# A change to a kernel

A Trainium2 kernel in raw Bass. Each change is traced through the code before it is run; then its result is given, and at the end why.

## The inputs

From the reference program:

~~~python
D_MODEL = 1024
BATCH = 1
SEQ = 1024
DEPTH = 1
HEAD_DIM = 64
NSA_HEADS = 4
NSA_KV_HEADS = 1
NSA_GROUP = NSA_HEADS // NSA_KV_HEADS
CMP_BLOCK = 32
CMP_STRIDE = 16
SEL_BLOCK = 32
SEL_TOPK = 4
WINDOW = 512
FORCE_SCORE = 1.0e4
S5_WIDTH = 256
S5_GROUP = 16
S5_GROUPS = S5_WIDTH // S5_GROUP
S5_STATE = 64
SB_HEADS = 4
D_FF = 2048
CONV_WIDTH = 3
Q_BLOCK = 128
NORM_EPS = 1e-6
NEG_INF = -1e30
N_BRANCHES = 3
NSA_Q = NSA_HEADS * HEAD_DIM
NSA_KV = NSA_KV_HEADS * HEAD_DIM
SB_WIDTH = SB_HEADS * HEAD_DIM
OFF_NSA_Q = 0
OFF_CMP = OFF_NSA_Q + NSA_Q
OFF_SEL = OFF_CMP + 2 * NSA_KV
OFF_WIN = OFF_SEL + 2 * NSA_KV
OFF_NSA_G = OFF_WIN + 2 * NSA_KV
OFF_S5 = OFF_NSA_G + NSA_HEADS * 3
OFF_SB = OFF_S5 + S5_WIDTH
OFF_MG = OFF_SB + 3 * SB_WIDTH
IN_COLS = OFF_MG + N_BRANCHES * D_MODEL
kernel_name = 'hybrid_nsa_s5_stickbreak_convffn'
~~~

The reference program's inputs, by name, type and shape:

~~~text
x: float32 [1, 1024, 1024]
norm_mix: float32 [1, 1024]
w_in: float32 [1, 1024, 4748]
nsa_q_gain: float32 [1, 64]
nsa_k_gain: float32 [1, 3, 64]
cmp_pe: float32 [1, 32, 64]
cmp_wk: float32 [1, 1, 32, 64, 64]
cmp_wv: float32 [1, 1, 32, 64, 64]
s5_a_re: float32 [1, 16, 64]
s5_a_im: float32 [1, 16, 64]
s5_log_dt: float32 [1, 16]
s5_b_re: float32 [1, 16, 64, 16]
s5_b_im: float32 [1, 16, 64, 16]
s5_c_re: float32 [1, 16, 16, 64]
s5_c_im: float32 [1, 16, 16, 64]
s5_d: float32 [1, 16, 16]
s5_w_glu: float32 [1, 256, 256]
w_br_nsa: float32 [1, 256, 1024]
w_br_s5: float32 [1, 256, 1024]
w_br_sb: float32 [1, 256, 1024]
w_out: float32 [1, 1024, 1024]
norm_ffn: float32 [1, 1024]
w_up: float32 [1, 1024, 4096]
conv_w: float32 [1, 3, 4096]
conv_b: float32 [1, 4096]
w_down: float32 [1, 2048, 1024]
~~~

## The kernel

This version passes the check below. Parts that the changes do not touch are left out, as marked.

~~~python
from contextlib import ExitStack
import concourse.bass as bass
from concourse import mybir
F32 = mybir.dt.float32
F32R = mybir.dt.float32r
BF16 = mybir.dt.bfloat16
I32 = mybir.dt.int32
ALU = mybir.AluOpType
ACT = mybir.ActivationFunctionType
AX = mybir.AxisListType
P = 128
D = 1024
L = 1024
KC = D // P
TB = L // P
HALF = 512
HD = 64
NH = 4
N_CMP = (L - 32) // 16 + 1
# ... lines 20 to 23 left out
EPS = 1e-6
NEG = -1e30
# ... lines 26 to 36 left out
PANELS = [("col", OFF_S5), ("col", OFF_S5 + P)]
# ... lines 38 to 47 left out
P_NSAMERGE = len(PANELS)
# ... lines 49 to 57 left out
def merge_panel(q):
    if q < 8:
        return P_S5MERGE + q if q < 4 else P_NSAPROJ + 5 + q - 4
    return (P_SBMERGE if q < 16 else P_NSAMERGE) + q % 8
def program(nc, x, norm_mix, w_in, nsa_q_gain, nsa_k_gain, cmp_pe, cmp_wk, cmp_wv,
# ... lines 63 to 65 left out
    with ctx:
        def sb(name, shape, dt=F32, at=ctx):
            return at.enter_context(nc.sbuf_tensor(name, shape, dt))
        def sem(name):
            return ctx.enter_context(nc.semaphore(name))
        ps = ctx.enter_context(nc.psum_tensor("ps", [P, 8, HALF], F32))
        hTh = sb("hTh", [P, KC, L], F32R)
        plain = ExitStack()
# ... lines 74 to 78 left out
        wl = sb("wl", [P, 2, SLOT], F32R)
        zero1 = sb("zero1", [P, 1])
        ident = sb("ident", [P, P])
# ... lines 82 to 88 stand in the diff
        sel_a = sb("sel_a", [P, TB, N_SEL], BF16)
        gain1 = sb("gain1", [P, KC])
        gain2 = sb("gain2", [P, KC])
        minus_gain2 = sb("minus_gain2", [P, KC])
        qgain = sb("qgain", [P, HD])
        kgain = sb("kgain", [P, 3, HD])
        peT = sb("peT", [P, 32])
        convw = sb("convw", [P, 3, 32])
        convb = sb("convb", [P, 32])
        rowss = sb("rowss", [P, 3, TB])
# ... lines 99 to 110 stand in the diff
        branch = ExitStack()
        br_h = sb("br_h", [P, 2, L], F32R, at=branch)
# ... lines 113 to 118 stand in the diff
        conv = sb("conv", [P, 2, 2, L], at=ffn)
        plain = ExitStack()
        hxh32 = sb("hxh32", [P, 12, HALF], at=plain)
        plain.close()
        hxh = sb("hxh", [P, 12, HALF], F32R, at=ffn)
        plain = ExitStack()
# ... lines 125 to 137 left out
        xn = [arena1[:, 1024 * i:1024 * (i + 1)] for i in range(6)]
# ... lines 139 to 184 left out
        STEPS = []
# ... lines 186 to 202 left out
        SB_FILLS = [(q, k) for q in range(4) for k in (range(10) if q == 0 else (0, 1, 2, 3, 8, 4, 5, 6, 7, 9))]
        def sb_fills(j):
# ... lines 205 to 208 left out
            rest = SB_FILLS[8:]
            n, w, i = len(rest), NJ - FILL0 - 8, j - FILL0 - 8
            return rest[n * i // w:n * (i + 1) // w]
        qT = arena1[:, 0:4096].rearrange("p (n h q) -> p n h q", n=TB, h=NH)
        kselT = arena1[:, 4096:5120]
        kwinT = arena1[:, 5120:6144]
# ... lines 215 to 220 stand in the diff
        kcmpT, vcmp = a3(3072, 64), a3(3136, 64)
        NB = NH * N_CMP
        pcmp = arena2[:, 0:4 * NB].rearrange("p (n h c) -> p n h c", n=4, h=NH)
# ... lines 224 to 247 left out
        def S(name):
            if name not in sems:
                sems[name] = sem(name)
            return sems[name]
# ... lines 252 to 266 left out
        for kind, arg in PANELS:
            n += n_prod(kind, arg)
            prod_after.append(n)
        def prod_before(p):
            return prod_after[p - 1] if p else 0
        landed, per_slot = [], [0, 0]
        for p, (kind, arg) in enumerate(PANELS):
# ... lines 274 to 279 stand in the diff
        def blocks(br, n):
            return list(range(max(0, n - 4), n + 1)) if br == "win" else list(range(n + 1))
        ROWS, PIECES = [], []
        for n in range(TB):
            for br in ("win", "sel"):
# ... lines 285 to 289 left out
        NPC = len(PIECES)
# ... lines 291 to 298 left out
        FILLS = 100
        fills = [("fill", k) for k in range(FILLS)]
# ... lines 301 to 308 left out
        F = lambda a, b=None: fills[a:a + 1 if b is None else b]
        PLAN = [("cmp", 0)] + F(0) + [("cmp", 1)] + F(1) + [("cmp", 2)] + F(2) + [("cmp", 3)] + F(3)
        PLAN += [("q", n) for n in range(4)] + F(4) + [("q", 4), ("q", 5)] + F(5) + [("q", 6), ("q", 7)] + F(6)
        PLAN += [("kt", 0)] + F(7, 10) + [("cs", 0)] + F(10) + [("cs", 1)] + F(11) + [("cs", 2)] + F(12) + [("cs", 3)]
        PLAN += F(13) + [("half", 0), ("soft", 0)] + F(14, 22) + [("split", 0)] + F(22, 37)
# ... lines 314 to 321 stand in the diff
                PLAN.append(("scale", ROW_END[i - LAG_SCALE]))
            if 0 <= i - LAG_T < NPC:
# ... lines 324 to 329 stand in the diff
                PLAN.append(("pv", i - LAG_PV))
            if i - LAG_OUT in N_END:
                PLAN.append(("o", N_END[i - LAG_OUT]))
# ... lines 333 to 338 stand in the diff
            return g if g < 8 else 4 + g % 4
        UP_LEFT = ["a11", "a12", "s1", "n2", "s4", "s3", "a22"]
        DN_LEFT = ["a12", "a11", "s1", "n2", "s4", "s3", "a22"]
# ... lines 342 to 390 left out
        for n, piece in enumerate(LOADS):
# ... lines 392 to 402 left out
        def landed_block(eng, piece):
            eng.wait_ge(S(f"landed{RAW_SLOT[piece]}"), RAW_COUNT[piece])
# ... lines 405 to 436 left out
        def _(eng):
            def load_x(tiles):
                for t in tiles:
                    eng.dma_start(merged[:, t, :], x[0, t * P:(t + 1) * P, :]).then_inc(S(f"landed{t}"), 16)
# ... lines 441 to 481 left out
            for p, (kind, arg) in enumerate(PANELS):
# ... lines 483 to 531 left out
                    eng.wait_ge(S("s5_y_ps"), 4)
                    load(wglu.rearrange("p (k n) -> p k n", k=2), s5_w_glu[0].rearrange("(k p) n -> p k n", p=P), "wglu_in")
                if p == P_NSAPROJ + 2:
# ... lines 535 to 540 stand in the diff
                    load_v(0)
                    load_v(1)
                if p - 2 in V_AFTER:
# ... lines 544 to 551 left out
            def load_block(piece):
                j, name = piece
                if piece in RAW_AFTER:
                    eng.wait_ge(S("fw_split"), RAW_AFTER[piece])
                if j == "dn":
                    kind, *at = DN_RIGHT[name // 8]
                    rows = slice(name % 8 * P, (name % 8 + 1) * P)
# ... lines 559 to 568 left out
                eng.dma_start(dst, src).then_inc(S(f"landed{RAW_SLOT[piece]}"), 16)
# ... lines 570 to 581 left out
            for hf in range(2):
                eng.dma_start(x2_dram[hf * HALF:(hf + 1) * HALF, :].rearrange("(t p) d -> p t d", p=P),
                              merged[:, 4 * hf:4 * hf + 4, :]).then_inc(S("x2_saved"), 16)
# ... lines 585 to 613 left out
        def _(eng):
            seq = [0]
            def then(ins):
                seq[0] += 1
                ins.then_inc(S("pool_seq"), 1)
                eng.wait_ge(S("pool_seq"), seq[0])
            def select(out_, pattern, op, fill, base, mult):
                then(eng.affine_select(out=out_, in_=out_, pattern=pattern, compare_op=op, fill=fill,
                                       base=base, channel_multiplier=mult))
# ... lines 623 to 630 left out
            def split(p, n, s_in, v_in, s_hi, s_lo):
# ... lines 632 to 636 left out
                eng.tensor_tensor(wl[:, p, 0:n], raw[:, p, 0:n], wh[:, p, 0:n].bitcast(F32),
                                  ALU.subtract).then_inc(s_lo, 1)
# ... lines 639 to 645 left out
            split_panel(0)
            split_panel(1)
            then(eng.memset(strict_mask[:, :], 0.0))
# ... lines 649 to 656 stand in the diff
            select(cmp_ok[:, :], [[-16, N_CMP]], ALU.is_ge, 0.0, -31, 1)
            then(eng.memset(sel_m[:, :, :], 1.0))
            select(sel_m[:, :, :], [[P, TB], [-32, N_SEL]], ALU.is_ge, 0.0, -32, 1)
            then(eng.memset(sel_m[:, :, 0:1], 0.0))
            then(eng.memset(sel_a[:, :, :], 0.0))
            select(sel_a[:, :, :], [[P, TB], [-32, N_SEL]], ALU.is_ge, FORCE, -32, 1)
# ... lines 663 to 674 stand in the diff
                          allow_small_or_imprecise_dtypes=True))
            then(eng.iota(kwinT[64:65, :], pattern=[[1, L]], base=0, channel_multiplier=0,
                          allow_small_or_imprecise_dtypes=True))
            then(eng.memset(kselT[96:P, :], 1.0))
            select(kselT[96:P, :], [[1, L]], ALU.is_ge, 0.0, 0, -32)
# ... lines 680 to 691 left out
            eng.memset(zero1[:, :], 0.0).then_inc(S("nsa_consts"), 1)
            eng.wait_ge(S("nsa_consts"), 1)
# ... lines 694 to 747 left out
        def _(eng):
            mm = eng.matmul
# ... lines 750 to 753 left out
            def norm_transposes(tag, hf, groups=range(KC)):
                eng.wait_ge(S("ident_ready"), 1)
                for c in groups:
                    g = hf * KC + c
                    if tag == "n2" and 8 <= g < 12:
                        eng.wait_ge(S("x2_part"), TB + g - 3)
                    elif tag == "n2" and g >= 4:
                        eng.wait_ge(S("n2lo"), 2 * g - 14 if g >= 8 else g - 3)
                    elif g >= 8:
                        eng.wait_ge(S(tag + "lo"), g - 3)
                    elif tag == "n2":
# ... lines 765 to 771 stand in the diff
            def panel_ready(p):
                eng.wait_ge(S("w_split"), p + 1)
            def col_half(p, hf, bank, part=None, low=None):
                s = p % 2
                for kc in range(KC) if part is None else (2 * part, 2 * part + 1):
# ... lines 777 to 803 left out
            def merge_piece(q, piece):
# ... lines 805 to 807 left out
                if piece < 2:
                    panel_ready(p)
                    eng.wait_ge(S("th_done"), 2 * (q - 1) + piece + 1)
                    if q == 16 and piece == 0:
                        eng.wait_ge(S("th_done"), 32)
                    if q == 16 and piece == 1:
                        eng.wait_ge(S("pT_read"), NPC)
# ... lines 815 to 818 left out
            def branch_half(q, hf):
# ... lines 820 to 829 left out
                elif q == 16:
                    eng.wait_ge(S("br_read"), 32)
                    eng.wait_ge(S("on_read"), TB)
# ... lines 833 to 846 left out
                ins.then_inc(S("cT_ps"), 1)
            def tile_transposes(hf, groups):
# ... lines 849 to 855 stand in the diff
                            eng.wait_ge(S("n1lo"), g - 3)
                        ins = eng.transpose(ps[:, n_bank(g), k * P:(k + 1) * P],
                                            xn[t % 6][:, c * P:(c + 1) * P], ident[:, :])
# ... lines 859 to 879 left out
            def lag_kernels():
                eng.wait_ge(S("e_ready"), 1)
                eng.wait_ge(S("main_free"), 9)
                for i in range(8):
                    for ri in range(2):
                        ins = mm(ps[:, 0, 32 * i:32 * i + 32], e_pow[ri][:, i, :, :].rearrange("p m c -> p (m c)"),
                                 cT[ri][:, 32 * i:32 * i + 32], start=i == 0 and ri == 0, stop=ri == 1,
                                 skip_group_check=True)
# ... lines 888 to 921 left out
            def s5_lags():
                eng.wait_ge(S("toep_in"), 16 * S5_CHUNK)
                eng.wait_ge(S("v_read"), 2)
                for b in range(4):
                    for k in range(4):
                        g = 2 * (b // 2 * 4 + k) + b % 2
                        mm(ps[:, 4 + b, k * P:(k + 1) * P], u_grp[:, g, :], toep[:, g, :], start=k == 0, stop=False,
                           skip_group_check=True)
# ... lines 930 to 973 left out
            def sb_z(j):
                g, h2, n, kb, nb, first = STEPS[2 * j]
                diag = kb + nb == n + 1
# ... lines 977 to 985 left out
                if diag:
                    for e in range(2):
                        ins = mm(ps[:, e, HALF - P:HALF], ident16[:, :], strict_mask[:, :], start=False, stop=True,
                                 skip_group_check=True)
# ... lines 990 to 999 left out
            def sb_pv(j):
                g, h2, n, kb, nb, first = STEPS[2 * j]
# ... lines 1002 to 1120 left out
            def x_free(i):
                if i < 2:
                    eng.wait_ge(S("cs_read"), 2)
                elif i - 2 in (4, 9):
                    eng.wait_ge(S("mk_read"), 1 + (i - 2) // 9)
# ... lines 1126 to 1129 left out
            for op in PLAN:
# ... lines 1131 to 1133 left out
                elif kind == "cmp":
# ... lines 1135 to 1138 left out
                    for l in range(8 * n, 8 * n + 8):
                        for b in range(2):
                            r = slice(64 * b, 64 * b + 64)
                            ins = mm(ps[0:N_CMP, 2 + b, 0:HD], cmp_in[r, l, :], cmp_w[r, l, :], start=l == 0, stop=l == 31,
                                     skip_group_check=True)
                            if l == 31:
                                ins.then_inc(S("cmp_done"), 1)
                elif kind == "kt":
                    eng.wait_ge(S("kcmp_normed"), 1)
                    eng.transpose(ps[0:HD, 2, 0:N_CMP], kcn, ident[0:N_CMP, 0:N_CMP]).then_inc(S("kcmpT_ps"), 1)
# ... lines 1149 to 1155 left out
                elif kind == "cs":
                    if n == 0:
                        eng.wait_ge(S("nsa_consts"), 1)
# ... lines 1159 to 1186 left out
                elif kind == "mk":
# ... lines 1188 to 1190 left out
                    for m in range(4):
                        ins = mm(ps[96:P, 4 + i % 2, m * P:(m + 1) * P], mbias[:, m, :], ident[:, :],
                                 start=True, stop=True, skip_group_check=True)
                    ins.then_inc(S("mk_fill"), 1)
# ... lines 1195 to 1201 stand in the diff
                        eng.wait_ge(S("pcT_read"), 8)
                        eng.wait_ge(S("cs_read"), 4)
# ... lines 1204 to 1211 stand in the diff
                    if diag:
                        ins = mm(ps[:, bank, w - P:w], ident16[:, :], diag_mask[:, :], start=False, stop=True,
                                 skip_group_check=True)
                    ins.then_inc(S("sc_fill"), 1)
                elif kind == "tp":
                    row, kb, nb, off = PIECES[n]
                    eng.wait_ge(S("p_scaled"), row + 1)
# ... lines 1219 to 1226 left out
                elif kind == "pv":
                    row, kb, nb, off = PIECES[n]
                    m, br, h = ROWS[row][:3]
                    eng.wait_ge(S("pT_read"), n + 1)
                    if br == "win" and h == 1 and off == 0:
                        if m >= 2:
                            eng.wait_ge(S("on_read"), m - 1)
                        else:
                            eng.wait_ge(S("cmp_out"), TB)
                            eng.wait_ge(S("cs_read"), 4)
# ... lines 1237 to 1247 left out
            def out_tiles(g, i, tiles):
                p = P_OUT + 4 * g + i
                panel_ready(p)
                for tb in tiles:
                    if i == 0:
# ... lines 1253 to 1258 left out
                        else:
                            eng.wait_ge(S("p_exp"), NPC)
                            eng.wait_ge(S("on_read"), TB)
# ... lines 1262 to 1280 left out
            def up_product(j, i):
                n = AT[j, i]
                eng.wait_ge(S("fw_split"), W_COUNT["low", n])
                bank = up_bank(j, ("c21", "c11", "c12", "c21", "c12", "c21", "c21")[i])
# ... lines 1285 to 1346 left out
        def _(eng):
            seq = [0]
            def then(ins):
                seq[0] += 1
                ins.then_inc(S("act_seq"), 1)
                eng.wait_ge(S("act_seq"), seq[0])
            def norm_tiles(tag, source_ready, t0, t1):
                for tb in range(t0, t1 + 1):
                    if tb < t1:
                        source_ready(tb)
# ... lines 1357 to 1367 stand in the diff
                    eng.wait_ge(S(tag + "ps"), g + 1)
                    eng.activation(hTh[:, c, hf * HALF:(hf + 1) * HALF], ps[:, n_bank(g, tag), :], ACT.Copy,
                                   scale=gain[:, c:c + 1]).then_inc(S(tag + "hi"), 1)
            def panel_high(p):
# ... lines 1372 to 1375 left out
                eng.activation(wh[:, p % 2, 0:n], raw[:, p % 2, 0:n], ACT.Copy).then_inc(S("w_hi"), 1)
# ... lines 1377 to 1379 left out
            norm_tiles("n1", x_ready, 0, 4)
# ... lines 1381 to 1383 left out
            norm_tiles("n1", x_ready, 4, TB)
            norm_high("n1", gain1, 1)
            def evac(m):
# ... lines 1387 to 1394 left out
                eng.activation(dst, ps[:, m % 4, :], ACT.Copy, scale=SCALE if 4 <= m < 8 else 1.0).then_inc(S("main_free"), 1)
# ... lines 1396 to 1426 left out
            eng.activation(g_lag, ps[:, 0, 0:256], ACT.Copy).then_inc(S("lag_read"), 1)
            for b in range(4):
                eng.wait_ge(S("wst_ps"), b + 1)
                eng.activation(w_in_st[:, b // 2, b % 2 * 4:b % 2 * 4 + 4, :].rearrange("p i n -> p (i n)"),
                               ps[:, 4 + b, :], ACT.Copy).then_inc(S("wst_read"), 1)
# ... lines 1432 to 1437 left out
            def merge_gate(q, hf):
# ... lines 1439 to 1443 left out
                elif q > 8:
                    eng.wait_ge(S("merge_done"), 2 * (q - 9) + hf + 1)
# ... lines 1446 to 1463 left out
            for j in range(NJ + 2):
# ... lines 1465 to 1477 left out
                if j in (S5_GLU + 1, S5_GLU + 3):
                    for hf in range(2):
# ... lines 1480 to 1495 stand in the diff
                    merge_gate(fill_piece(n)[0], fill_piece(n)[1] // 4)
                elif kind == "q" and n % 2:
# ... lines 1498 to 1501 left out
                elif kind == "split":
                    eng.wait_ge(S("prod"), prod_after[merge_panel(7)])
                    eng.wait_ge(S("o_read"), 4)
                    for k in range(2):
                        eng.activation(br_h[:, k, :], mixT[:, k, :], ACT.Copy).then_inc(S("mix_hi"), 1)
# ... lines 1507 to 1512 left out
                elif kind == "pc":
                    eng.wait_ge(S("pc_fill"), n + 1)
                    if n >= 2:
                        eng.wait_ge(S("pvc_done"), n - 1)
# ... lines 1517 to 1522 stand in the diff
                    if end >= 4:
                        eng.wait_ge(S("pT_ps"), end - 3)
                    else:
                        eng.wait_ge(S("pvc_done"), TB)
                        eng.wait_ge(S("mk_fill"), 2)
                    for i in range(NPC):
                        row, kb, nb, off = PIECES[i]
# ... lines 1530 to 1534 left out
                elif kind == "tp":
# ... lines 1536 to 1542 left out
                    eng.activation(pT_slot(n % 4, nb), src, ACT.Copy).then_inc(S("pT_read"), 1)
            def mixed_high(j):
                eng.wait_ge(S("merge_done"), 16 + 2 * j + 2)
                dst = first_h[:, j, :] if j < 3 else hTh[:, j, :]
                eng.activation(dst, merged[:, j, :], ACT.Copy, scale=0.5).then_inc(S("mT_hi"), 1)
# ... lines 1548 to 1555 left out
            def weight_high(n):
# ... lines 1557 to 1567 left out
                eng.activation(whf[:, w_slot(n)], raw_piece(n), ACT.Copy).then_inc(S("fw_hi"), 1)
# ... lines 1569 to 1583 left out
            def copy_x(j, i):
# ... lines 1585 to 1588 left out
                eng.activation(x_copy[:, :], ps[:, up_bank(j, "c21"), :], ACT.Copy).then_inc(S("up_copied"), 1)
# ... lines 1590 to 1593 left out
            def dn_high(f):
# ... lines 1595 to 1610 left out
                eng.activation(high, src, ACT.Copy).then_inc(S("dn_hi_x"), 1)
# ... lines 1612 to 1618 left out
            x2_ready = lambda tb: eng.wait_ge(S("x2_part"), TB + tb + 1)
            norm_tiles("n2", x2_ready, 0, 4)
# ... lines 1621 to 1623 left out
            norm_tiles("n2", x2_ready, 4, 6)
            norm_high("n2", gain2, 0, range(4, KC))
            norm_tiles("n2", x2_ready, 6, TB)
# ... lines 1627 to 1634 left out
            for c in range(4):
                eng.wait_ge(S("n2lo"), 21 + c)
                eng.activation(hxh[:, 4 + c, :], hx32[:, 4 + c, :], ACT.Copy).then_inc(S("n2hi"), 1)
            weight_high(6)
            for c in range(4):
                eng.wait_ge(S("n2lo"), 25 + c)
                eng.activation(hxh[:, c, :], hx32[:, c, :], ACT.Copy).then_inc(S("n2hi"), 1)
# ... lines 1642 to 1651 left out
            for c in range(4):
                eng.activation(hTh[:, c, T1], hxh32[:, 8 + c, :], ACT.Copy).then_inc(S("n2hi"), 1)
# ... lines 1654 to 1656 left out
            for c in range(4):
                eng.wait_ge(S("n2lo"), 37 + c)
                eng.activation(hxh[:, 8 + c, :], hx32[:, 8 + c, :], ACT.Copy).then_inc(S("n2hi"), 1)
# ... lines 1660 to 1681 left out
        def _(eng):
            seq = [0]
            tt, ts, stt = eng.tensor_tensor, eng.tensor_scalar, eng.scalar_tensor_tensor
            def then(ins):
                seq[0] += 1
                ins.then_inc(S("dve_seq"), 1)
                eng.wait_ge(S("dve_seq"), seq[0])
            def over(ap, shape):
                return ap.broadcast_to(shape)
            def norm_tiles(tag, t0, t1, before=lambda tb: None):
# ... lines 1692 to 1706 stand in the diff
                    t = slice(hf * HALF, (hf + 1) * HALF)
                    eng.wait_ge(S(tag + "hi"), g + 1)
                    stt(hTl[:, c, t], ps[:, n_bank(g, tag), :], gain[:, c:c + 1], hTh[:, c, t].bitcast(F32),
                        ALU.mult, ALU.subtract).then_inc(S(tag + "lo"), 1)
# ... lines 1711 to 1715 left out
            norm_tiles("n1", 0, 4)
            norm_low("n1", gain1, 0)
            norm_tiles("n1", 4, TB)
# ... lines 1719 to 1732 left out
            ts(sm(9), sm(10), TWO_PI / 4, None, ALU.add).then_inc(S("s5_angles"), 1)
# ... lines 1734 to 1830 left out
            ts(cT[1], ps[:, 0, 256:512], -1.0, None, ALU.mult).then_inc(S("cT_read"), 1)
            powers(e_pow, p_rev, b_bar, (ALU.subtract, ALU.add)).then_inc(S("e_ready"), 1)
# ... lines 1833 to 1850 left out
            powers(c_pow, p_nat, c_own, (ALU.add, ALU.subtract)).then_inc(S("c_pow"), 1)
# ... lines 1852 to 1907 left out
            def merge(q, halves=(0, 1)):
                p = merge_panel(q)
                th = th_s5 if q < 7 else th_nsa
                for hf in halves:
                    t = slice(hf * HALF, (hf + 1) * HALF)
# ... lines 1913 to 1918 stand in the diff
                        eng.wait_ge(S("br_read"), 2 * q + hf + 1)
                        tt(merged[:, q % 8, t], merged[:, q % 8, t], th[:, t], ALU.add
                           ).then_inc(S("merge_done"), 1)
            eng.wait_ge(S("consts"), 1)
            carries = [0]
            def sb_scan(c):
                g, h, n, kb, nb, first = STEPS[c]
# ... lines 1926 to 1935 left out
            def sb_weight(c):
                c0, e = c_left(c), c % 2
                eng.wait_ge(S("stick_done"), c + 1)
                if STEPS[c][3]:
                    carries[0] += 1
                    eng.tensor_copy(rowss[:, 0, e:e + 1], stick[e][:, c0:c0 + 1]).then_inc(S("carry"), 1)
# ... lines 1942 to 1991 left out
            sqk = sq_tmp[:, 0:1024].rearrange("p (t b d) -> p t b d", t=TB, b=2)
            eng.wait_ge(S("kv_read"), 2)
            then(tt(sqk, kvv, kvv, ALU.mult))
            then(eng.tensor_reduce(small[:, 32:48], sq_tmp[:, 0:1024].rearrange("p (a d) -> p a d", d=HD), AX.X, ALU.add))
# ... lines 1996 to 2003 stand in the diff
            then(tt(kvv, kvv, over(rk, (P, TB, 2, HD)), ALU.mult))
            tt(kvv, kvv, over(kgain[:, 1:3, :].unsqueeze(1), (P, TB, 2, HD)), ALU.mult).then_inc(S("k_normed"), 1)
            then(tt(qv, qv, over(small[:, 96:128].unsqueeze(2), (P, 32, HD)), ALU.mult))
            tt(qv, qv, over(qgain[:, :].unsqueeze(1), (P, 32, HD)), ALU.mult).then_inc(S("q_normed"), 1)
            for q in range(4, 6):
                merge(q)
            for b in range(4):
                eng.wait_ge(S("kT_ps"), b + 1)
                dst = kselT if b < 2 else kwinT
                eng.tensor_copy(dst[0:HD, (b % 2) * HALF:(b % 2 + 1) * HALF], ps[0:HD, 4 + b, :]
                                ).then_inc(S("kT_read"), 1)
            eng.wait_ge(S("cmp_done"), 1)
            eng.tensor_copy(kcn, ps[0:N_CMP, 2, 0:HD]).then_inc(S("cmp_read"), 1)
# ... lines 2017 to 2026 stand in the diff
            def compressed(hb):
                eng.wait_ge(S("nsa_consts"), 1)
                if hb:
                    eng.wait_ge(S("pc_fill"), 4)
                for i in range(2):
# ... lines 2032 to 2037 left out
                    ins.then_inc(S("cs_read"), 1)
                eng.wait_ge(S("cs_read"), 2 * hb + 2)
                pc3 = pcmp.rearrange("p n h c -> p (n h) c")
                then(eng.tensor_reduce(cmax, pc3, AX.X, ALU.max, negate=True))
                tt(pc3, pc3, over(cmax.unsqueeze(2), (P, 16, N_CMP)), ALU.add).then_inc(S("pc_sub"), 1)
            def select_blocks(hb):
# ... lines 2044 to 2070 left out
                ts(mbias, imp, -NEG, None, ALU.mult).then_inc(S("mask_ready"), 1)
            def row_max(i):
                row, kb, nb, off = PIECES[i]
# ... lines 2074 to 2077 left out
                eng.wait_ge(S("sc_fill"), i + 1)
# ... lines 2079 to 2085 left out
            def scale_row(row):
                m, br, h, end = ROWS[row]
# ... lines 2088 to 2095 left out
                first = end - (PIECES[end][3] > 0)
                p = prow(first, PIECES[end][3] + PIECES[end][2])
                ts(p, p, c, None, ALU.mult).then_inc(S("p_scaled"), 1)
            for op in PLAN:
# ... lines 2100 to 2109 left out
                elif kind == "kt":
                    eng.wait_ge(S("kcmpT_ps"), 1)
                    eng.tensor_copy(kcmpT[0:HD, 0:N_CMP], ps[0:HD, 2, 0:N_CMP]).then_inc(S("kcmp_read"), 1)
# ... lines 2113 to 2121 left out
                elif kind == "mk":
                    eng.wait_ge(S("mk_fill"), n + 1)
                    for m in range(4):
# ... lines 2125 to 2130 stand in the diff
                    scale_row(n)
                elif kind == "o":
                    end = {m: i for i, m in N_END.items()}[n]
                    eng.wait_ge(S("pv_nsa"), PV_COUNT[end])
                    eng.wait_ge(S("cmp_out"), TB)
# ... lines 2136 to 2138 left out
            eng.wait_ge(S("on_read"), TB)
            eng.wait_ge(S("prod"), prod_after[P_SBMERGE + 7])
            for k in range(2):
                then(eng.tensor_copy(br_h[:, k, :], mixT[:, k, :]))
                tt(br_l[:, k, :], mixT[:, k, :], br_h[:, k, :].bitcast(F32), ALU.subtract).then_inc(S("br_ready"), 1)
            def mixed_low(j):
                eng.wait_ge(S("mT_hi"), j + 1)
                high, low = (first_h[:, j, :], first_l[:, j, :]) if j < 3 else (hTh[:, j, :], hTl[:, j, :])
                stt(low, merged[:, j, :], 0.5, high.bitcast(F32), ALU.mult, ALU.subtract).then_inc(S("mT_lo"), 1)
# ... lines 2148 to 2163 left out
            norm_tiles("n2", 0, 4, lambda tb: x2_part(1, tb + 2) if tb < 2 else None)
# ... lines 2165 to 2167 left out
            norm_tiles("n2", 4, 6)
# ... lines 2169 to 2171 left out
            norm_tiles("n2", 6, TB)
# ... lines 2173 to 2178 left out
            def taps(j, k):
# ... lines 2180 to 2184 left out
                stt(buf[:, 1:L], src[:, 0:L - 1], w(1), buf[:, 1:L], ALU.mult, ALU.add).then_inc(S("tap1"), 1)
                eng.wait_ge(S("tap1"), 2 * j + k + 1)
                stt(buf[:, 2:L], src[:, 0:L - 2], w(0), buf[:, 2:L], ALU.mult, ALU.add).then_inc(S("up_read"), 1)
# ... lines 2188 to 2195 left out
            def h_low(g, high):
                eng.wait_ge(S("n2hi"), high)
                stt(hTl[:, g % KC, T1], ps[:, n_bank(g), :], gain2[:, g % KC:g % KC + 1],
                    hTh[:, g % KC, T1].bitcast(F32), ALU.mult, ALU.subtract).then_inc(S("n2lo"), 1)
# ... lines 2200 to 2211 left out
            for c in range(4):
                stt(hx32[:, 4 + c, :], ps[:, n_bank(12 + c), :], gain2[:, 4 + c:5 + c], hx32[:, 4 + c, :],
                    ALU.mult, ALU.subtract).then_inc(S("n2lo"), 1)
            for c in range(4):
                stt(hx32[:, c, :], ps[:, n_bank(12 + c), :], minus_gain2[:, 4 + c:5 + c], hxh32[:, 8 + c, :],
                    ALU.mult, ALU.subtract).then_inc(S("n2lo"), 1)
# ... lines 2218 to 2254 left out
            def dn_low(f):
# ... lines 2256 to 2258 left out
                tt(low, src, high.bitcast(F32), ALU.subtract).then_inc(S("dn_x"), 1)
            def dn_s3(u):
                a11, a12, a21, a22 = [act_part(k, hf, u) for hf in range(2) for k in range(2)]
                tt(a11, a11, a21, ALU.subtract).then_inc(S("dn_in_place"), 1)
            def dn_d(u):
                a11, a12, a21, a22 = [act_part(k, hf, u) for hf in range(2) for k in range(2)]
                tt(a12, a22, a12, ALU.subtract).then_inc(S("dn_in_place"), 1)
# ... lines 2266 to 2301 left out
def kernel(**inputs):
# ... lines 2303 to 2308 left out
    for name in _INS:
        a = _np.ascontiguousarray(inputs[name])
        arrays[f"in_{name}"] = a
        args.append(nc.dram_tensor(f"in_{name}", a.shape, _mybir.dt.from_np(a.dtype), kind="ExternalInput").ap())
# ... lines 2313 to 2317 left out
~~~

## The check

Each version is built for the chip and then run in the instruction-level simulator with its race detector on. The run must end, and the outputs must be finite and agree with the reference within bounds. A version can fail by a data race, a semaphore race, a deadlock, NaN or inf, wrong values, a read of memory that it has not written, or a refusal by the build. The simulator fills memory that was never written with NaN and refuses most reads of bytes that still belong to an earlier tile.

## Change 1, to the kernel above

~~~diff
--- before.py
+++ after.py
@@ -82,7 +82,7 @@
         ident16 = sb("ident16", [P, P], BF16)
         strict_mask = sb("strict_mask", [P, P], BF16)
         diag_mask = sb("diag_mask", [P, P], BF16)
-        edge_mask = sb("edge_mask", [P, P], BF16)
+        edge_mask = strict_mask
         cmp_mask = sb("cmp_mask", [P, TB, N_CMP], BF16)
         cmp_ok = sb("cmp_ok", [P, N_CMP])
         sel_m = sb("sel_m", [P, TB, N_SEL], BF16)
@@ -99,12 +99,18 @@
         gates = sb("gates", [P, TB, 12])
         small = sb("small", [P, 512])
         mix = ExitStack()
-        merged = sb("merged", [P, 8, L], at=mix)
+        plain = ExitStack()
+        merged = sb("merged", [P, 8, L], at=plain)
+        plain.close()
+        merged_r = sb("merged_r", [P, 8, L], F32R, at=mix)
         first = ExitStack()
         first_h = sb("first_h", [P, 3, L], F32R, at=first)
         first_l = sb("first_l", [P, 3, L], F32R, at=first)
         first.close()
-        arena1 = sb("arena1", [P, 6144], at=mix)
+        plain = ExitStack()
+        arena1 = sb("arena1", [P, 6144], at=plain)
+        plain.close()
+        arena1_r = sb("arena1_r", [P, 6144], F32R, at=mix)
         mixT = sb("mixT", [P, 2, L], at=mix)
         arena2 = sb("arena2", [P, 2048], at=mix)
         arena3 = sb("arena3", [P, 4112], at=mix)
@@ -113,6 +119,7 @@
         br_l = sb("br_l", [P, 2, L], F32R, at=branch)
         branch.close()
         work0 = sb("work0", [P, 4096], at=mix)
+        q_low = sb("q_low", [P, HALF], F32R, at=mix)
         mix.close()
         ffn = ExitStack()
         act = sb("act", [P, 10, L], at=ffn)
@@ -215,6 +222,11 @@
         sq_tmp = arena1[:, 4096:6144]
         cmp_in = arena1[:, 0:32 * N_CMP].rearrange("p (l n) -> p l n", l=32)
         cmp_w = arena1[:, 2016:4064].rearrange("p (l e) -> p l e", l=32)
+        qT_r = arena1_r[:, 0:4096].rearrange("p (n h q) -> p n h q", n=TB, h=NH)
+        kT2 = [arena1[:, 4096:5120], arena1[:, 5120:6144]]
+        kT2_r = [arena1_r[:, 4096:5120], arena1_r[:, 5120:6144]]
+        def q_pair(m):
+            return merged_r[:, 2, m % 2 * HALF:(m % 2 + 1) * HALF]
         q_tok = arena2[:, :].rearrange("p (t c) -> p t c", t=TB)
         kv_tok = a3(0, 2048).rearrange("p (t c) -> p t c", t=TB)
         kvcT = a3(2048, 1024)
@@ -274,6 +286,7 @@
             per_slot[p % 2] += 32 if kind == "merge" else 16
             landed.append(per_slot[p % 2])
         v_dram = nc.dram_tensor("v_down", (4, FF // 2, HALF), F32, kind="Internal").ap()
+        merged_dram = nc.dram_tensor("merged_keep", (3, P, L), F32, kind="Internal").ap()
         act_dram = nc.dram_tensor("act_spill", (6, P, L), F32, kind="Internal").ap()
         lag_dram = nc.dram_tensor("lag_keep", (16, 16, S5_CHUNK, 16), F32, kind="Internal").ap()
         block = ctx.enter_context(nc.Block())
@@ -314,8 +327,12 @@
         PLAN += [("pc", 0), ("pc", 1)] + F(37) + [("pvc", 0), ("pc", 2)] + F(38) + [("pvc", 1), ("pc", 3)] + F(39) + [("pvc", 2)]
         PLAN += F(40) + [("mk", 0), ("pvc", 3)] + F(41) + [("half", 1)] + F(42, 45) + [("soft", 1)] + F(45, 52)
         PLAN += [("pc", 4), ("pc", 5)] + F(52) + [("pvc", 4), ("pc", 6)] + F(53) + [("pvc", 5), ("pc", 7)] + F(54) + [("pvc", 6)]
-        PLAN += [("mk", 1), ("pvc", 7)] + F(55, 58)
-        rest = fills[58:]
+        PLAN += [("mk", 1), ("ka", 0), ("ka", 1), ("pvc", 7)] + F(55) + [("qa", 0), ("kb", 0)] + F(56) + [("kb", 1), ("qb", 0)]
+        PLAN += [("qa", 1)] + F(57, 60) + [("qb", 1)]
+        rest = fills[60:]
+        TILE_AT = {row[0]: ROWS.index(row) for row in reversed(ROWS)}
+        TILE_AT = {m: [i for i, piece in enumerate(PIECES) if piece[0] == row][0] for m, row in TILE_AT.items()}
+        PREP = {TILE_AT[m - 1] + d: (kind, m) for m in range(2, TB) for kind, d in (("qa", 1), ("qb", 4))}
         LAG_EXP, LAG_SCALE, LAG_T, LAG_PV, LAG_OUT = 1, 2, 5, 6, 7
         for i in range(NPC + LAG_OUT + 1):
             if i - LAG_SCALE in ROW_END:
@@ -324,6 +341,8 @@
                 PLAN.append(("tp", i - LAG_T))
             if i < NPC:
                 PLAN.append(("sc", i))
+            if i in PREP:
+                PLAN.append(PREP[i])
             if i - LAG_EXP in ROW_END:
                 PLAN.append(("exp", ROW_END[i - LAG_EXP]))
             if i - LAG_PV in PV_EVEN:
@@ -333,6 +352,7 @@
             take = round(len(rest) / (NPC - i)) if i < NPC else 0
             PLAN += rest[:take]
             rest = rest[take:]
+        first = {"n1": 0, "n2": TB}
         def n_bank(g, tag="n1"):
             if tag == "n2" and g < 8:
                 return g % 4
@@ -535,6 +555,14 @@
                     eng.wait_ge(S("pv_done"), NJ)
                     eng.dma_start(cmp_w[0:HD], cmp_wk[0, 0].rearrange("l d e -> d l e")).then_inc(S("cmpw_in"), 16)
                     eng.dma_start(cmp_w[HD:P], cmp_wv[0, 0].rearrange("l d e -> d l e")).then_inc(S("cmpw_in"), 16)
+                if p == merge_panel(10) + 3:
+                    eng.wait_ge(S("merge_done"), 6)
+                    for j in range(3):
+                        eng.dma_start(merged_dram[j], merged[:, j, :]).then_inc(S("merged_moved"), 16)
+                if p == P_NSAMERGE + 1:
+                    eng.wait_ge(S("sc_fill"), NPC)
+                    for j in range(3):
+                        eng.dma_start(merged[:, j, :], merged_dram[j]).then_inc(S("merged_moved"), 16)
                 if p == P_NSAMERGE + 2:
                     eng.wait_ge(S("pT_ps"), NPC)
                     eng.wait_ge(S("pv_nsa"), len(PV_OPS))
@@ -649,8 +677,6 @@
             select(strict_mask[:, :], [[-1, P]], ALU.is_gt, NEG, 0, 1)
             then(eng.memset(diag_mask[:, :], 0.0))
             select(diag_mask[:, :], [[-1, P]], ALU.is_ge, NEG, 0, 1)
-            then(eng.memset(edge_mask[:, :], 0.0))
-            select(edge_mask[:, :], [[1, P]], ALU.is_gt, NEG, 0, -1)
             then(eng.memset(cmp_mask[:, :, :], 0.0))
             select(cmp_mask[:, :, :], [[P, TB], [-16, N_CMP]], ALU.is_ge, NEG, -31, 1)
             then(eng.memset(cmp_ok[:, :], 1.0))
@@ -663,12 +689,14 @@
             select(sel_a[:, :, :], [[P, TB], [-32, N_SEL]], ALU.is_ge, -1.0, 0, 1)
             eng.memset(sel_a[:, :, 0:1], FORCE).then_inc(S("consts"), 1)
             split_panel(2)
-            eng.wait_ge(S("n1xn"), TB)
+            eng.wait_ge(S("norm_xn"), TB)
             eng.memset(s5w[:, 4096:6144], 0.0).then_inc(S("toep_zero"), 1)
             for p in range(3, P_NSAPROJ + 9):
                 split_panel(p)
             eng.wait_ge(S("normed"), 1)
             eng.wait_ge(S("w_split"), P_NSAPROJ + 9)
+            then(eng.memset(edge_mask[:, :], 0.0))
+            select(edge_mask[:, :], [[1, P]], ALU.is_gt, NEG, 0, -1)
             then(eng.memset(kselT[64:P, :], 0.0))
             then(eng.memset(kwinT[64:96, :], 0.0))
             then(eng.iota(kselT[64:65, :], pattern=[[1, L]], base=0, channel_multiplier=0,
@@ -765,7 +793,7 @@
                         eng.wait_ge(S("x2_part"), TB + g + 1)
                     for k in range(4):
                         t = 4 * hf + k
-                        eng.wait_ge(S(tag + "xn"), t + 1)
+                        eng.wait_ge(S("norm_xn"), first[tag] + t + 1)
                         ins = eng.transpose(ps[:, n_bank(g, tag), k * P:(k + 1) * P],
                                             xn[t % 6][:, c * P:(c + 1) * P], ident[:, :])
                     ins.then_inc(S(tag + "ps"), 1)
@@ -849,7 +877,7 @@
                 eng.wait_ge(S("ident_ready"), 1)
                 for k in range(4):
                     t = 4 * hf + k
-                    eng.wait_ge(S("n1xn"), t + 1)
+                    eng.wait_ge(S("norm_xn"), t + 1)
                     for c in groups:
                         g = hf * KC + c
                         if g >= 8 and k == 0:
@@ -1195,7 +1223,12 @@
                 elif kind == "sc":
                     row, kb, nb, off = PIECES[n]
                     m, br, h = ROWS[row][:3]
-                    kT, rows = (kselT, P) if br == "sel" else (kwinT, HD + 1)
+                    b, rows = (0, P) if br == "sel" else (1, HD + 1)
+                    if n == TILE_AT[m]:
+                        eng.wait_ge(S("nsa_own"), m + 3)
+                        eng.wait_ge(S("nsa_moved"), 32 + 16 * max(2, m + 1))
+                    if n == 0:
+                        eng.wait_ge(S("nsa_lo"), 2)
                     if n >= 3:
                         eng.wait_ge(S("p_exp"), n - 2)
                     else:
@@ -1204,8 +1237,11 @@
                         eng.wait_ge(S("mk_read"), 2)
                     bank, w = 4 + n % 3, nb * P
                     edge, diag = br == "win" and kb == m - 4, kb + nb == m + 1
-                    ins = mm(ps[:, bank, 0:w], qT[0:rows, m, h, :], kT[0:rows, kb * P:kb * P + w],
-                             start=True, stop=not (edge or diag), skip_group_check=True)
+                    keys = slice(kb * P, kb * P + w)
+                    mm(ps[:, bank, 0:w], q_pair(m)[:, h * P:(h + 1) * P], merged_r[:, b, keys], start=True, stop=False,
+                       skip_group_check=True)
+                    ins = mm(ps[:, bank, 0:w], qT_r[0:rows, m, h, :], kT2_r[b][0:rows, keys],
+                             start=False, stop=not (edge or diag), skip_group_check=True)
                     if edge:
                         ins = mm(ps[:, bank, 0:P], ident16[:, :], edge_mask[:, :], start=False, stop=not diag,
                                  skip_group_check=True)
@@ -1357,11 +1393,11 @@
                         if tb >= 6:
                             eng.wait_ge(S(tag + "ps"), 8)
                         eng.activation(xn[tb % 6], merged[:, tb, :], ACT.Square,
-                                       accum_out=rowss[:, 0, tb:tb + 1]).then_inc(S(tag + "ss"), 1)
+                                       accum_out=rowss[:, 0, tb:tb + 1]).then_inc(S("norm_ss"), 1)
                     if tb > t0:
-                        eng.wait_ge(S(tag + "ms"), tb)
+                        eng.wait_ge(S("norm_ms"), first[tag] + tb)
                         eng.activation(rowss[:, 1, tb - 1:tb], rowss[:, 1, tb - 1:tb], ACT.Sqrt
-                                       ).then_inc(S(tag + "rt"), 1)
+                                       ).then_inc(S("norm_rt"), 1)
             def norm_high(tag, gain, hf, groups=range(KC)):
                 for c in groups:
                     g = hf * KC + c
@@ -1480,16 +1516,16 @@
                         k = j - S5_GLU - 1 + hf
                         eng.wait_ge(S("glu_ps"), k + 1)
                         eng.activation(gl[k], ps[:, 6 + hf, :], ACT.Sigmoid).then_inc(S("glu_sig"), 1)
-            eng.wait_ge(S("qk_ms"), 1)
-            eng.activation(small[:, 48:96], small[:, 0:48], ACT.Sqrt).then_inc(S("qk_rt"), 1)
+            eng.wait_ge(S("key_ms"), 1)
+            eng.activation(small[:, 48:96], small[:, 0:48], ACT.Sqrt).then_inc(S("key_rt"), 1)
             eng.wait_ge(S("kv_read"), 2)
             eng.activation(gates[:, :, :].rearrange("p a b -> p (a b)"), gates[:, :, :].rearrange("p a b -> p (a b)"),
                            ACT.Sigmoid).then_inc(S("gates_ready"), 1)
             for q in range(4, 6):
                 for hf in range(2):
                     merge_gate(q, hf)
-            eng.wait_ge(S("kc_ms"), 1)
-            eng.activation(small[0:N_CMP, 162:163], small[0:N_CMP, 161:162], ACT.Sqrt).then_inc(S("kc_rt"), 1)
+            eng.wait_ge(S("key_ms"), 2)
+            eng.activation(small[0:N_CMP, 162:163], small[0:N_CMP, 161:162], ACT.Sqrt).then_inc(S("key_rt"), 1)
             for op in PLAN:
                 kind, n = op[0], op[1]
                 if kind == "fill" and fill_piece(n)[1] in (3, 7):
@@ -1517,6 +1553,27 @@
                     i = n + n // 4
                     eng.activation(pcT[n % 2][0:N_CMP, :], ps[0:N_CMP, 4 + i % 2, :], ACT.Copy
                                    ).then_inc(S("pcT_read"), 1)
+                elif kind == "ka":
+                    eng.wait_ge(S("merged_moved"), 48)
+                    eng.wait_ge(S("nsa_consts"), 1)
+                    eng.activation(merged_r[0:HD, n, :], kT2[n][0:HD], ACT.Copy).then_inc(S("nsa_hi"), 1)
+                elif kind == "kb":
+                    r = slice(HD, P if n == 0 else 96)
+                    eng.activation(kT2_r[n][r], kT2[n][r], ACT.Copy).then_inc(S("nsa_own"), 1)
+                    eng.wait_ge(S("nsa_hi"), n + 1)
+                    eng.dma_start(merged_r[HD:P, n, :].bitcast(F32), merged_r[0:HD, n, :].bitcast(F32)).then_inc(S("nsa_moved"), 16)
+                elif kind == "qa":
+                    if n >= 2:
+                        eng.wait_ge(S("sc_fill"), TILE_AT[n - 1])
+                    else:
+                        eng.wait_ge(S("cs_read"), 4)
+                    eng.activation(q_pair(n)[0:HD], qT[0:HD, n, :, :].rearrange("p h q -> p (h q)"), ACT.Copy
+                                   ).then_inc(S("nsa_hi"), 1)
+                elif kind == "qb":
+                    eng.wait_ge(S("nsa_lo"), n + 3)
+                    eng.wait_ge(S("mk_read"), 1 + n // 4)
+                    eng.activation(qT_r[:, n, :, :], qT[:, n, :, :], ACT.Copy).then_inc(S("nsa_own"), 1)
+                    eng.dma_start(q_pair(n)[HD:P].bitcast(F32), q_low[0:HD].bitcast(F32)).then_inc(S("nsa_moved"), 16)
                 elif kind == "exp":
                     end = ROWS[n][3]
                     eng.wait_ge(S("max_ready"), n + 1)
@@ -1692,15 +1749,15 @@
                 for tb in range(t0, t1 + 1):
                     if tb < t1:
                         before(tb)
-                        eng.wait_ge(S(tag + "ss"), tb + 1)
+                        eng.wait_ge(S("norm_ss"), first[tag] + tb + 1)
                         ts(rowss[:, 1, tb:tb + 1], rowss[:, 0, tb:tb + 1], 1.0 / D, EPS, ALU.mult, ALU.add
-                           ).then_inc(S(tag + "ms"), 1)
+                           ).then_inc(S("norm_ms"), 1)
                     if tb > t0:
                         t = tb - 1
-                        eng.wait_ge(S(tag + "rt"), t + 1)
+                        eng.wait_ge(S("norm_rt"), first[tag] + t + 1)
                         then(eng.reciprocal(rowss[:, 2, t:t + 1], rowss[:, 1, t:t + 1]))
                         ts(xn[t % 6], merged[:, t, :], rowss[:, 2, t:t + 1], None, ALU.mult
-                           ).then_inc(S(tag + "xn"), 1)
+                           ).then_inc(S("norm_xn"), 1)
             def norm_low(tag, gain, hf, groups=range(KC)):
                 for c in groups:
                     g = hf * KC + c
@@ -1913,6 +1970,8 @@
                     bank = 6 if q < 4 else 2 if 8 <= q < 16 else 6 + hf if q < 6 else 2 + hf
                     eng.wait_ge(S("th_done"), 2 * q + hf + 1)
                     eng.wait_ge(S("prod"), prod_before(p) + branch_prod(q, hf))
+                    if q == 16:
+                        eng.wait_ge(S("merged_moved"), 96)
                     dst = merged[:, q % 8, t] if q < 8 else th[:, t]
                     stt(dst, th[:, t], 1.0, ps[:, bank, :], ALU.add, ALU.mult).then_inc(S("br_read"), 1)
                     if q >= 8:
@@ -1996,8 +2055,8 @@
             then(tt(sqq, qv, qv, ALU.mult))
             eng.tensor_reduce(small[:, 0:32], sqq, AX.X, ALU.add).then_inc(S("normed"), 1)
             eng.wait_ge(S("normed"), 1)
-            ts(small[:, 0:48], small[:, 0:48], 1.0 / HD, EPS, ALU.mult, ALU.add).then_inc(S("qk_ms"), 1)
-            eng.wait_ge(S("qk_rt"), 1)
+            ts(small[:, 0:48], small[:, 0:48], 1.0 / HD, EPS, ALU.mult, ALU.add).then_inc(S("key_ms"), 1)
+            eng.wait_ge(S("key_rt"), 1)
             then(eng.reciprocal(small[:, 96:144], small[:, 48:96]))
             then(ts(small[:, 96:128], small[:, 96:128], SCALE, None, ALU.mult))
             rk = small[:, 128:144].rearrange("p (t b o) -> p t b o", t=TB, o=1)
@@ -2017,10 +2076,10 @@
             eng.wait_ge(S("cmp_read"), 1)
             then(tt(kcsq, kcn, kcn, ALU.mult))
             then(eng.tensor_reduce(small[0:N_CMP, 160:161], kcsq, AX.X, ALU.add))
-            ts(small[0:N_CMP, 161:162], small[0:N_CMP, 160:161], 1.0 / HD, EPS, ALU.mult, ALU.add).then_inc(S("kc_ms"), 1)
+            ts(small[0:N_CMP, 161:162], small[0:N_CMP, 160:161], 1.0 / HD, EPS, ALU.mult, ALU.add).then_inc(S("key_ms"), 1)
             eng.wait_ge(S("cmp_done"), 2)
             eng.tensor_copy(vcmp[0:N_CMP, :], ps[0:N_CMP, 3, 0:HD]).then_inc(S("cmp_read"), 1)
-            eng.wait_ge(S("kc_rt"), 1)
+            eng.wait_ge(S("key_rt"), 2)
             then(eng.reciprocal(small[0:N_CMP, 163:164], small[0:N_CMP, 162:163]))
             stt(kcn, kcn, small[0:N_CMP, 163:164], kgain[0:N_CMP, 0, :], ALU.mult, ALU.mult).then_inc(S("kcmp_normed"), 1)
             eng.wait_ge(S("gates_ready"), 1)
@@ -2125,6 +2184,15 @@
                         ins = eng.tensor_copy(qT[96:P, 4 * n + m, :, :],
                                               over(ps[96:P, 4 + n % 2, m * P:(m + 1) * P].unsqueeze(1), (32, NH, P)))
                     ins.then_inc(S("mk_read"), 1)
+                elif kind == "ka":
+                    eng.wait_ge(S("nsa_hi"), n + 1)
+                    tt(kT2_r[n][0:HD], kT2[n][0:HD], merged_r[0:HD, n, :].bitcast(F32), ALU.subtract).then_inc(S("nsa_lo"), 1)
+                elif kind == "qa":
+                    eng.wait_ge(S("nsa_hi"), n + 3)
+                    if n:
+                        eng.wait_ge(S("nsa_moved"), 32 + 16 * n)
+                    tt(q_low[0:HD], qT[0:HD, n, :, :].rearrange("p h q -> p (h q)"), q_pair(n)[0:HD].bitcast(F32),
+                       ALU.subtract).then_inc(S("nsa_lo"), 1)
                 elif kind == "sc":
                     row_max(n)
                 elif kind == "scale":
~~~

### Trace

1. The diff, in order.
 - `edge_mask` becomes an alias of `strict_mask`.
 - `merged` and `arena1` become closed plain allocations, with F32R twins `merged_r` and `arena1_r` over the same bytes.
 - `q_low` (2 KiB per partition) joins `mix`.
 - Views `qT_r`, `kT2`, `kT2_r` and `q_pair(m)` are added, plus DRAM `merged_keep`.
 - PLAN gains `ka`, `kb`, `qa`, `qb`; `first` becomes a dict.
 - The DMA queue saves and restores `merged[:, 0:3]` under `merged_moved`.
 - Pool builds `edge_mask` late.
 - The norm semaphores merge into `norm_*`, and `qk_*`/`kc_*` into `key_*`.
 - PE `sc` uses two F32R matmuls in place of one F32.
 - ACT and DVE get the four preparation ops. `merge(16)` waits for `merged_moved` 96.

2. Does the late mask overwrite a mask still in use? `strict_mask` is read by `sb_z` on PE. Pool writes `edge_mask` after `eng.wait_ge(S("normed"), 1)`, which DVE raises after its stick-breaking scans of those products. PE reads `edge_mask` only in `sc`; before that, `cs` 0 waits for `nsa_consts`, raised after `then(...)` has serialised the Pool writes. Closed from both sides.

3. Are the shared norm semaphores ambiguous? Each has one incrementing engine: `norm_ss` and `norm_rt` ACT, `norm_ms` and `norm_xn` DVE. For n1 the base is 0 and tile 7 reaches 8; for n2, tile 0 waits for 9. Pool's `norm_xn` wait of 8 matches the old `n1xn` wait. `key_ms` is 1 after the q/k scaling and 2 after the compressed keys; `key_rt` is 1, then 2. The name `first` is reused: the printed unpackings into `first` sit inside helper functions (`sb_z`, `sb_pv`, `sb_scan`, `scale_row`), so they are local. Left-out lines cannot be judged.

4. Is `merged[:, 0:3]` final when saved? `merge_done` rises only for q >= 8, twice per q, so 6 means q = 8, 9, 10, whose rows are 0, 1, 2. The later q 11..15 touch rows 3..7. Three saves give 48. `ka` waits for 48 before ACT writes row 0 or 1, and `qa`, later on ACT, writes row 2. Could a restore fill that 48? Restores wait for `sc_fill` NPC, which needs `nsa_own` and hence `ka`. So 48 counts saves only, and 96 counts everything.

5. Can the save deadlock? It sits at `merge_panel(10) + 3`, the q = 13 panel. `SB_FILLS` shows ten pieces per q; 100 fills would then be q 6..15, which agrees with `split` after fill 21 waiting for q = 7. The `fill_piece` lines are left out. On that count q = 10 is fills 40..49, and `ka` follows fill 54. Reaching panel 13 needs at most the panel 11 split, already needed for fill 50. Panels 11 and 12 are requested ahead of the wait, so q = 10 can finish.
 The restore at `P_NSAMERGE + 1` holds the queue until all scores are issued; planned fills stop at q = 15, so scores need no later panel.

6. Key preparation. ACT `ka` 0 copies `kT2[0][0:HD]` into `merged_r[0:HD, 0, :]`: `nsa_hi` 1. DVE then writes the remainder in place: `nsa_lo` 1. The second key gives 2 and 2. `kb` rounds rows 64:128 of the selected keys and 64:96 of the window keys, so ACT and DVE touch different partitions. Its DMA waits for `nsa_hi` n+1, then copies the high rows to partitions 64..127. Both sides are bitcast to F32, so no cast is requested on an HWDGE queue; the Trainium skill's DMA page allows casts only from GpSimd. Window `sc` uses rows 0:65, all inside 0:96.

7. Query preparation, first trips. `qa` 0 waits for `cs_read` 4, so every old `cs` read of F32 `qT` is complete; it raises `nsa_hi` to 3. DVE writes `q_low` and raises `nsa_lo` to 3. `qb` 0 waits for 3 and `mk_read` 1, rounds `qT` tile 0 in place (`nsa_own` 3 after two `kb`), and sends `q_low`. `qa` 1 on DVE waits for `nsa_moved` 48: only `kb` 0, `kb` 1 and `qb` 0 have been issued, as `qb` 1 needs this very `nsa_lo`. So `q_low` is free at its overwrite.

8. Are intermediate DMA counts on `nsa_moved` trusted? The Trainium skill's DMA page warns that two transfers in flight on one semaphore can satisfy an early count. At m = 0 PE waits for `32 + 16*max(2, 1)` = 64, all four transfers; `qb` 2 cannot start, since `qa` 2 waits for `sc_fill` `TILE_AT[1]`. At m = 1 the wait is 64 again, already observed. At m = 2 it is 80, and `qb` 3 depends on `sc_fill` `TILE_AT[2]`. At m = 7 it is 160, two keys plus eight queries times 16. Each wait counts all transfers issued.

9. Slot reuse and cycles: `q_pair(m)` shares its half row with m-2. `qa` m waits until all pieces before `TILE_AT[m-1]` are filled, so tile m-2 has been read. `qa` lies at `TILE_AT[m-1] + 1`, `qb` at +4; with at least eight pieces per tile both precede tile m. At `qa`, PE's last required `sc` needs `p_exp` at `TILE_AT[m-1] - 3`, whose exponentials stand earlier on ACT. The DVE op waits on ACT's half of the same plan entry, and `qb` on the earlier DVE half. No cycle appears.

10. Values. The first matmul gives (q high + q low) times k high, as both halves of `merged_r[b]` hold k high. The second gives rounded q times k low plus the bias rows. Row 64 of the keys is an integer up to 1023 and rows 96.. are 0 or 1. The query's rows 64..95 are filled in left-out lines; the old selected product read them too. The order of rounding leaves a small error only.

11. Operands and bytes: stationary at most [128,128] and moving up to 512 columns, both F32R; activations start at partition 0 or 64. DVE inputs of `ka` and `qa` both start at partition 0, so no cross-quadrant pair arises. `merged` and `merged_r` keep one address by the stack pattern already used for `hxh32`/`hxh`. Growth is 2 KiB less 256 bytes; the total cannot be formed. Semaphore names fall by one net.

12. Restored rows: `merge(16)` waits for 96 before its accumulation, and q = 17, 18 follow on DVE. The riskiest access is PE reading `q_pair(m)[64:128]` landed by DMA; `eng.wait_ge(S("nsa_moved"), 32 + 16 * max(2, m + 1))` closes it. The remaining doubt lies in left-out fill positions and the builder's F32R rules. A pass is forecast.

Verdict before the run: it passes the check (chance of passing: 77 in 100).

### Result

The version passed the check. It also gave the right result on a Trainium2 chip.

## Why change 1 passed

A near version read memory that it had not written, or went out of bounds:

~~~text
RuntimeError: Attempt to read data for sbuf tensor merged (id: 32) accessed memory that's potentially conflicting with
  - merged_r (line 68, 
~~~

From that version to this one:

~~~diff
--- before.py
+++ after.py
@@ -120,8 +120,5 @@
         branch.close()
         work0 = sb("work0", [P, 4096], at=mix)
-        plain = ExitStack()
-        q_low = sb("q_low", [P, HALF], at=plain)
-        plain.close()
-        q_low_r = sb("q_low_r", [P, HALF], F32R, at=mix)
+        q_low = sb("q_low", [P, HALF], F32R, at=mix)
         mix.close()
         ffn = ExitStack()
@@ -229,6 +226,6 @@
         kT2 = [arena1[:, 4096:5120], arena1[:, 5120:6144]]
         kT2_r = [arena1_r[:, 4096:5120], arena1_r[:, 5120:6144]]
-        def q_pair(m, t=None):
-            return (merged_r if t is None else t)[:, 2, m % 2 * HALF:(m % 2 + 1) * HALF]
+        def q_pair(m):
+            return merged_r[:, 2, m % 2 * HALF:(m % 2 + 1) * HALF]
         q_tok = arena2[:, :].rearrange("p (t c) -> p t c", t=TB)
         kv_tok = a3(0, 2048).rearrange("p (t c) -> p t c", t=TB)
@@ -1565,5 +1562,5 @@
                     eng.activation(kT2_r[n][r], kT2[n][r], ACT.Copy).then_inc(S("nsa_own"), 1)
                     eng.wait_ge(S("nsa_hi"), n + 1)
-                    eng.dma_start(merged[HD:P, n, :], merged[0:HD, n, :]).then_inc(S("nsa_moved"), 16)
+                    eng.dma_start(merged_r[HD:P, n, :].bitcast(F32), merged_r[0:HD, n, :].bitcast(F32)).then_inc(S("nsa_moved"), 16)
                 elif kind == "qa":
                     if n >= 2:
@@ -1577,5 +1574,5 @@
                     eng.wait_ge(S("mk_read"), 1 + n // 4)
                     eng.activation(qT_r[:, n, :, :], qT[:, n, :, :], ACT.Copy).then_inc(S("nsa_own"), 1)
-                    eng.dma_start(q_pair(n, merged)[HD:P], q_low[0:HD]).then_inc(S("nsa_moved"), 16)
+                    eng.dma_start(q_pair(n)[HD:P].bitcast(F32), q_low[0:HD].bitcast(F32)).then_inc(S("nsa_moved"), 16)
                 elif kind == "exp":
                     end = ROWS[n][3]
@@ -2190,10 +2187,10 @@
                 elif kind == "ka":
                     eng.wait_ge(S("nsa_hi"), n + 1)
-                    tt(kT2_r[n][0:HD], kT2[n][0:HD], merged[0:HD, n, :], ALU.subtract).then_inc(S("nsa_lo"), 1)
+                    tt(kT2_r[n][0:HD], kT2[n][0:HD], merged_r[0:HD, n, :].bitcast(F32), ALU.subtract).then_inc(S("nsa_lo"), 1)
                 elif kind == "qa":
                     eng.wait_ge(S("nsa_hi"), n + 3)
                     if n:
                         eng.wait_ge(S("nsa_moved"), 32 + 16 * n)
-                    tt(q_low_r[0:HD], qT[0:HD, n, :, :].rearrange("p h q -> p (h q)"), q_pair(n, merged)[0:HD],
+                    tt(q_low[0:HD], qT[0:HD, n, :, :].rearrange("p h q -> p (h q)"), q_pair(n)[0:HD].bitcast(F32),
                        ALU.subtract).then_inc(S("nsa_lo"), 1)
                 elif kind == "sc":
~~~

The easiest place to break is the aliasing of `merged` with `merged_r`: two names over the same bytes. ACT writes the rounded high parts through `merged_r` (`ka`, `qa`), and DVE and `kb`'s DMA must then read them.

The near version read them as `merged[0:HD, n, :]` and `q_pair(n, merged)[0:HD]`. The simulator stopped with "Attempt to read data for sbuf tensor merged", naming `merged_r` as the conflict. The rule comes from that message and the stated check: the simulator refuses most reads, under one tensor name, of bytes last written under another.

This version reads `merged_r[0:HD, n, :].bitcast(F32)` and `q_pair(n)[0:HD].bitcast(F32)`, so the owning name stays and only the dtype view changes. The message does not give the instruction; `ka`'s read on DVE or `kb`'s key DMA is likely the first. `q_low` read after a write to `q_low_r` had the same form.

The way back is closed too: the restore writes `merged[:, j, :]` over whole rows, and `merge` at q = 16 waits for `merged_moved` 96 before reading `merged`. `arena1` also holds: `qb` reads `qT` tile n, still last written under `arena1`, in the same instruction that writes `qT_r`. The near version on a chip: not run.

The trace in hindsight. The forecast was right. Step 8's reason for tile 2 does not suffice, though its conclusion holds; The deciding work was steps 4 to 9, the ordering of saves, preparation and moves, and their counts (48, 64, 80, 160) recount correctly. Step 8 rests tile 2 on `sc_fill`, but a count of `TILE_AT[2]` is reached before PE passes tile 2's wait, so it alone does not hold `qb` 3 back; the closing line is DVE's `eng.wait_ge(S("nsa_moved"), 32 + 16 * n)`, which for n = 3 demands 80 before `qb` 3 can issue. Step 11 noted that `merged` and `merged_r` share an address but never asked under which name each read is made, the fault of the near version. Step 5 (fill positions, `fill_piece`) and step 10 (query rows 64 to 95) rested on left-out lines; the pass settles those doubts, the F32R rules and the space.

To carry over. Where a change puts two tensor names of different dtype over the same SBUF bytes, check for every read that its name is the one that last wrote those bytes, and, to read bytes written as F32R as F32, use a bitcast of that name.
